# A change to a kernel

A Trainium2 kernel in raw Bass. Each change is traced through the code before it is run; then its result is given, and at the end why.

## The inputs

From the reference program:

~~~python
D_MODEL = 1024
BATCH = 1
SEQ = 512
DEPTH = 2
HEAD_DIM = 128
N_Q_HEADS = D_MODEL // HEAD_DIM
N_KV_HEADS = N_Q_HEADS // 4
W_ATT = N_Q_HEADS * HEAD_DIM
W_KV = N_KV_HEADS * HEAD_DIM
W_SC = D_MODEL
SC_WIDTH = 3
W_CF = D_MODEL
CF_WIDTH = 31
GRID_W = 64
Q_BLOCK = 128
ROPE_THETA = 10000.0
RMS_EPS = 1e-6
LN_EPS = 1e-5
SPLITS = (W_SC, W_SC, W_SC, W_SC,
          W_ATT, W_KV, W_KV, W_ATT,
          W_CF, W_CF, W_CF,
          D_MODEL, D_MODEL, D_MODEL)
P_IN = sum(SPLITS)
kernel_name = "hybrid_conv_gqa_conformer_encoder"
_drawn_inputs = setup_inputs
def setup_inputs(seed: int = 0) -> dict:
    key = jax.random.key(seed)
    ks = jax.random.split(key, 16)
    f32 = jnp.float32
    L, D = DEPTH, D_MODEL
    def nrm(k, shape, scale):
        return jax.random.normal(k, shape, f32) * scale
    return {
        "x": nrm(ks[0], (BATCH, SEQ, D), 1.0),
        "norm_pre": 1.0 + nrm(ks[1], (L, D), 0.05),
        "norm_post": 1.0 + nrm(ks[2], (L, D), 0.05),
        "w_in": nrm(ks[3], (L, D, P_IN), D ** -0.5),
        "conv_a_w": nrm(ks[4], (L, SC_WIDTH, W_SC), SC_WIDTH ** -0.5),
        "q_norm": 1.0 + nrm(ks[5], (L, HEAD_DIM), 0.05),
        "k_norm": 1.0 + nrm(ks[6], (L, HEAD_DIM), 0.05),
        "conv_c_w": nrm(ks[7], (L, CF_WIDTH, W_CF), CF_WIDTH ** -0.5),
        "conv_c_b": nrm(ks[8], (L, W_CF), 0.02),
        "ln_c_g": 1.0 + nrm(ks[9], (L, W_CF), 0.05),
        "ln_c_b": nrm(ks[10], (L, W_CF), 0.02),
        "w_out_a": nrm(ks[11], (L, W_SC, D), W_SC ** -0.5),
        "w_out_b": nrm(ks[12], (L, W_ATT, D), W_ATT ** -0.5),
        "w_out_c": nrm(ks[13], (L, W_CF, D), W_CF ** -0.5),
        "w_o": nrm(ks[14], (L, D, D), D ** -0.5),
    }
def setup_inputs(seed=0):
    import zlib
    import numpy as np
    out = dict(_drawn_inputs(seed))
    spreads = {}
    factors = {'q_norm': 8.0, 'k_norm': 8.0, 'ln_c_b': 4.606}
    for name, (base, spread) in spreads.items():
        noise = np.random.default_rng([zlib.crc32(name.encode()), seed]).standard_normal(out[name].shape)
        drawn = base * np.exp(spread * noise) if base else spread * noise
        out[name] = __import__('jax').numpy.asarray(drawn.astype(out[name].dtype))
    for name, factor in factors.items():
        out[name] = (out[name] * factor).astype(out[name].dtype)
    return out
~~~

## The kernel

This version passes the check below. Parts that the changes do not touch are left out, as marked.

~~~python
from contextlib import ExitStack
import numpy as np
import concourse.bass as bass
from concourse import mybir
from concourse.alu_op_type import AluOpType as ALU
F32 = mybir.dt.float32
F32R = mybir.dt.float32r
ACT = mybir.ActivationFunctionType
AX_X = mybir.AxisListType.X
P = 128
D = 1024
SEQ = 512
DEPTH = 2
KC = D // P
TB = SEQ // P
HEADS = KC
KV_HEADS = 2
GROUP = HEADS // KV_HEADS
TAPS_A, TAPS_C = 3, 31
PAD_A, PAD_C = TAPS_A // 2, TAPS_C // 2
RMS_EPS, LN_EPS = 1e-6, 1e-5
SCALE = float(P) ** -0.5
GRID_W, THETA = 64, 10000.0
SPLIT_NAMES = ("a_b", "a_c", "a_x", "a_g", "q", "k", "v", "b_g", "c_u", "c_v", "c_g", "m_a", "m_b", "m_c")
SPLIT_BLOCKS = (KC, KC, KC, KC, HEADS, KV_HEADS, KV_HEADS, KC, KC, KC, KC, KC, KC, KC)
FIRST_BLOCK = {n: sum(SPLIT_BLOCKS[:i]) for i, n in enumerate(SPLIT_NAMES)}
UNIT_TILES = ("q", "a_c", "a_x", "a_b", "a_g", "b_g", "c_v", "c_u")
UT = len(UNIT_TILES)
GROUP_SLABS = 2 + GROUP * UT
GROUP_USES = TB + GROUP * UT
SLAB_A = KV_HEADS * GROUP_SLABS
USE_A = KV_HEADS * GROUP_USES
SLAB_B, USE_B = SLAB_A + 2 * KC, USE_A + 2 * KC
SLAB_G, USE_G = SLAB_B + 2 * KC, USE_B + 2 * KC
SLAB_C, USE_C = SLAB_G + KC, USE_G + KC
SLAB_O, USE_O = SLAB_C + 2 * KC, USE_C + 2 * KC
QUARTERS = 4
LAYER_SLABS = SLAB_O + KC
LAYER_USES = USE_O + QUARTERS * TB
BANKS = 4
LAYER_TURNS = LAYER_USES // BANKS
PC_C = 0
PC_BIAS = PC_C + (KC + 1) * TAPS_C
PC_A = PC_BIAS + KC + 1
PC_LNG = PC_A + KC * TAPS_A
PC_LNB = PC_LNG + KC
PC_GQ = PC_LNB + KC
PC_GK = PC_GQ + 1
PC_N = PC_GK + 1
# ... lines 50 to 64 left out
def encoder_kernel(nc, x, slabs, params, pre_gain, post_gain, ident, rot, cos, sin, residual, out):
    with ExitStack() as ctx:
        def sb(name, shape, dt=F32, where=ctx):
            return where.enter_context(nc.sbuf_tensor(name, shape, dt))
        def sem(name):
            return ctx.enter_context(nc.semaphore(name))
        h_hi, h_lo = sb("h_hi", [P, KC, SEQ], F32R), sb("h_lo", [P, KC, SEQ], F32R)
        with ExitStack() as p1_time:
            p1_hi, p1_lo = (sb(n, [P, KC, SEQ], F32R, p1_time) for n in ("p1_hi", "p1_lo"))
        alt_hi, alt_lo = sb("alt_hi", [P, 2, KC, P], F32R), sb("alt_lo", [P, 2, KC, P], F32R)
        sb("p1_rest", [P, KC, SEQ])
        p2_hi, p2_lo = sb("p2_hi", [P, KC, SEQ], F32R), sb("p2_lo", [P, KC, SEQ], F32R)
        cc = sb("cc", [P, KC + 1, SEQ])
        xres = cc[:, 1:KC + 1, :].rearrange("p (t a) n -> p t (a n)", t=TB)
        raw = sb("raw", [P, 2, KC, P])
        w_hi, w_lo = sb("w_hi", [P, 2, KC, P], F32R), sb("w_lo", [P, 2, KC, P], F32R)
        with ExitStack() as attention_time:
# ... lines 82 to 84 left out
            pt_hi, pt_lo = (sb(n, [P, 2, SEQ], F32R, attention_time) for n in ("pt_hi", "pt_lo"))
            g_hi, g_lo = (sb(n, [P, SEQ], F32R, attention_time) for n in ("g_hi", "g_lo"))
            r_hi, r_lo = (sb(n, [P, SEQ], F32R, attention_time) for n in ("r_hi", "r_lo"))
            rope1, rope2 = (sb(n, [P, SEQ], F32, attention_time) for n in ("rope1", "rope2"))
        k_raw = probs[:, 0, :].rearrange("p (t n) -> p t n", t=TB)
        k_junk = probs[:, 1, 0:P]
        with ExitStack() as y_time:
            y = sb("y", [P, KC, SEQ], F32, y_time)
            sq = sb("sq", [P, KC, SEQ], F32, y_time)
        xn = sb("xn", [P, 2, D])
        junk = sb("junk", [P, 2 * D])
        yo = sb("yo", [P, TB, D])
        rot_f = sb("attention_rest", [P, 2 * SEQ])[:, 0:P]
# ... lines 98 to 100 left out
        gpre, gpost = sb("gpre", [P, D]), sb("gpost", [P, D])
# ... lines 102 to 109 left out
        ident_sb, rot_r = sb("ident_sb", [P, P]), sb("rot_r", [P, P], F32R)
        mean_w = sb("mean_w", [P, P])
# ... lines 112 to 118 left out
        mx, nb, rs, ri = (sb(n, [P, TB]) for n in ("mx", "nb", "rs", "ri"))
        bank = [ctx.enter_context(nc.psum_tensor(f"bank{i}", [P, SEQ], F32)) for i in range(BANKS)]
        ps_s, ps_t, ps_o, ps_c = (ctx.enter_context(nc.psum_tensor(n, [P, SEQ], F32)) for n in ("ps_s", "ps_t", "ps_o", "ps_c"))
        const_ld, saved, store = sem("const_ld"), sem("saved"), sem("store")
        xr_ld = [sem(f"xr_ld{t}") for t in range(TB)]
        pre_ld, post_ld = sem("pre_ld"), sem("post_ld")
        slab_ld = [sem(f"slab_ld{i}") for i in range(2)]
        hi_ready, lo_ready = sem("hi_ready"), sem("lo_ready")
# ... lines 127 to 129 left out
        rot_ready, par_ld, taps_ready = sem("rot_ready"), sem("par_ld"), sem("taps_ready")
# ... lines 131 to 139 left out
        b_tanh, b_val, b_hi, b_lo = (sem(n) for n in ("b_tanh", "b_val", "b_hi", "b_lo"))
        a_conv, a_tanh, a_val, a_hi, a_lo = (
            sem(n) for n in ("a_conv", "a_tanh", "a_val", "a_hi", "a_lo"))
        c_step, c_ready = sem("c_step"), sem("c_ready")
        m_tanh, m_val, y_ready, y_hi, y_lo = (sem(n) for n in ("m_tanh", "m_val", "y_ready", "y_hi", "y_lo"))
        ln_mean, ln_xc, ln_sq, ln_var, ln_sd, ln_r = (sem(n) for n in ("ln_mean", "ln_xc", "ln_sq", "ln_var", "ln_sd", "ln_r"))
        n_z, n_n, n_t, n_s, g_t, n_v, n_hi, n_lo = (
            sem(n) for n in ("n_z", "n_n", "n_t", "n_s", "g_t", "n_v", "n_hi", "n_lo"))
        o_sq, o_ss, o_ms, o_r, o_scaled = (sem(n) for n in ("o_sq", "o_ss", "o_ms", "o_r", "o_scaled"))
        def free_at(turns, b):
            return turns + b // BANKS + 1
        def taken_at(turns, b):
            return turns + b // BANKS + 2
        block = ctx.enter_context(nc.Block())
        @block.sync
        def _(sp):
            with sp.Fori(0, DEPTH * LAYER_SLABS // 2) as n2:
                for s in range(2):
                    sp.wait_ge(lo_ready, n2 * 2 + s + 1)
                    sp.dma_start(raw[:, s, :, :], slabs[n2, s]).then_inc(slab_ld[s], 16)
        @block.gpsimd
        def _(pool):
            pool.memset(ones[:], 1.0).then_inc(setup, 1)
            pool.memset(mean_w[:], 1.0 / D).then_inc(setup, 1)
            pool.memset(half_neg[:], -0.5).then_inc(setup, 1)
            pool.memset(ln_eps[:], LN_EPS).then_inc(setup, 1)
            pool.memset(upad[:], 0.0).then_inc(setup, 1)
            pool.memset(axpad[:], 0.0).then_inc(setup, 1)
            pool.memset(rs[:, 0:1], 0.0).then_inc(lo_ready, 2)
            pool.memset(rs[:, 1:2], 0.0).then_inc(mm_done, 2)
            pool.memset(rs[:, 2:3], 0.0).then_inc(c_ready, 1)
            for b in range(BANKS):
                pool.memset(mx[:, b:b + 1], 0.0).then_inc(taken[b], 1)
            pool.wait_ge(setup, 6)
            def lo(base, s, hi_to=w_hi, lo_to=w_lo):
                pool.wait_ge(hi_ready, base + s + 1)
                pool.tensor_tensor(lo_to[:, s % 2], raw[:, s % 2], hi_to[:, s % 2].bitcast(F32), ALU.subtract)\
                    .then_inc(lo_ready, 1)
            def power(ready, value, out, ms, done):
                pool.wait_ge(ready, value)
                pool.tensor_tensor(out, ms, half_neg[:, 0:out.shape[1]], ALU.pow).then_inc(done, 1)
            with pool.Fori(0, DEPTH) as l:
                for t in range(TB):
                    if t == 2:
                        for s in range(2):
                            lo(l * LAYER_SLABS, s)
                    power(x_ms, l * TB + t + 1, rx[:, t:t + 1], ms_x[:, t:t + 1], x_r)
                with pool.Fori(0, KV_HEADS) as g:
                    for s in range(2):
                        lo(l * LAYER_SLABS + g * GROUP_SLABS + 2, s)
                    power(k_ms, l * KV_HEADS + g + 1, rk[:], ms_k[:], k_r)
                    with pool.Fori(0, GROUP) as i:
                        base = l * LAYER_SLABS + g * GROUP_SLABS + i * UT + 2
                        u = l * HEADS + g * GROUP + i
                        for s in range(2, UT + 2):
                            lo(base, s)
                            if s == 2:
                                power(q_ms, u + 1, rq[:], ms_q[:], q_r)
                with pool.Fori(0, (SLAB_O - SLAB_A) // 2) as j:
                    for s in range(2):
                        lo(l * LAYER_SLABS + SLAB_A + 2 + j * 2, s)
                for q in range(1, QUARTERS):
                    for s in range(2):
                        hl = (w_hi, w_lo) if q % 2 == 0 else (alt_hi, alt_lo)
                        lo(l * LAYER_SLABS + SLAB_O + 2 * q, s, *hl)
                for t in range(TB):
                    power(o_ms, l * TB + t + 1, ro[:, t:t + 1], ms_o[:, t:t + 1], o_r)
        @block.scalar
        def _(act):
            for t in range(TB):
                act.dma_start(xres[:, t, :], x[t * P:(t + 1) * P, :]).then_inc(xr_ld[t], 16)
            act.dma_start(gpre[:], pre_gain[0].broadcast_to((P, D))).then_inc(pre_ld, 16)
            act.dma_start(ident_sb[:], ident).then_inc(const_ld, 16)
            act.dma_start(rot_f, rot).then_inc(const_ld, 16)
            act.dma_start(cos_sb[:], cos).then_inc(const_ld, 16)
            act.dma_start(sin_sb[:], sin).then_inc(const_ld, 16)
            act.dma_start(par[:], params[0]).then_inc(par_ld, 16)
            act.wait_ge(const_ld, 4 * 16)
            act.activation(rot_r[:], rot_f, ACT.Copy).then_inc(rot_ready, 1)
            def hi(base, s, use, hi_to=w_hi):
                act.wait_ge(slab_ld[s % 2], base * 8 + (s // 2 + 1) * 16)
                act.wait_ge(mm_done, use + (s - 1))
                act.activation(hi_to[:, s % 2], raw[:, s % 2], ACT.Copy).then_inc(hi_ready, 1)
            with act.Fori(0, DEPTH) as l:
                for t in range(TB):
                    if t == 2:
# ... lines 226 to 228 left out
                    if t:
                        act.wait_ge(x_sq, l * TB + t)
                    act.activation(junk[:, 0:D], xres[:, t, :], ACT.Square, accum_out=ss_x[:, t:t + 1]).then_inc(x_sq, 1)
                act.dma_start(residual.rearrange("(t p) n -> p t n", p=P), xres).then_inc(saved, 16)
                act.wait_ge(par_ld, l * 16 + 16)
                for n in range(2 * TB):
                    t, half = n // 2, n % 2
# ... lines 236 to 239 left out
                with act.Fori(0, KV_HEADS) as g:
                    base = l * LAYER_SLABS + g * GROUP_SLABS
                    use = l * LAYER_USES + g * GROUP_USES + 2
                    kg = l * KV_HEADS + g
                    for t in range(TB):
                        act.wait_ge(mm_done, use + t + 1)
                        if t == TB - 1:
                            hi(base + 2, 0, use + TB + 1)
                            hi(base + 2, 1, use + TB)
                        if t:
                            act.wait_ge(k_sq, kg * TB + t)
# ... lines 251 to 253 left out
                    def unit(i, first):
                        base = l * LAYER_SLABS + g * GROUP_SLABS + i * UT + 2
                        use = l * LAYER_USES + g * GROUP_USES + i * UT + TB + 2
                        turns = l * LAYER_TURNS + g * (GROUP_USES // BANKS) + i * (UT // BANKS) + 1
                        u = l * HEADS + g * GROUP + i
                        j = g * GROUP + i
                        rope = kg * (GROUP + 1) + i + 1
                        def exps(t):
                            act.wait_ge(s_nb, u * TB + t + 1)
                            act.activation(probs[:, t, :], ps_s[:], ACT.Exp, bias=nb[:, t:t + 1],
                                           scale=srq[:, t:t + 1], accum_out=rs[:, t:t + 1]).then_inc(s_exp, 1)
                        def pt_part(t):
                            act.wait_ge(pt_tr, u * TB + t + 1)
                            if t >= 2:
                                act.wait_ge(pv_done, u * TB + t - 1)
                            act.activation(pt_hi[:, t % 2, :], ps_t[:], ACT.Copy).then_inc(pt_hi_ready, 1)
                        if first:
                            act.wait_ge(k_tr, kg + 1)
                            act.activation(g_hi[:], ps_t[:], ACT.Copy, scale=par[:, PC_GK:PC_GK + 1]).then_inc(g_hi_ready, 1)
                        hi(base, 2, use)
                        if first:
                            act.wait_ge(roped, rope)
                            act.activation(k_hi[:], rope1[:], ACT.Copy).then_inc(r_hi_ready, 1)
                        act.activation(g_hi[:], bank[0][:], ACT.Copy, scale=par[:, PC_GQ:PC_GQ + 1]).then_inc(g_hi_ready, 1)
                        act.activation(val[:], bank[0][:], ACT.Square).then_inc(q_sq, 1)
                        hi(base, 3, use)
                        act.activation(ac_sb[:], bank[1][:], ACT.Copy).then_inc(taken[1], 1)
                        act.wait_ge(roped, rope + 1)
                        act.activation(r_hi[:], rope1[:], ACT.Copy).then_inc(r_hi_ready, 1)
                        hi(base, 4, use)
                        exps(0)
                        exps(1)
                        hi(base, 5, use)
                        exps(2)
                        exps(3)
                        hi(base, 6, use)
                        act.activation(gate[:], bank[0][:], ACT.Tanh, scale=0.5).then_inc(a_tanh, 1)
                        pt_part(0)
                        hi(base, 7, use)
                        pt_part(1)
                        act.wait_ge(taken[0], taken_at(turns, 4))
                        act.activation(gate[:], bank[1][:], ACT.Tanh, scale=0.5).then_inc(b_tanh, 1)
                        act.wait_ge(a_val, u + 1)
                        act.activation(p1_hi[:, j, :], val[:], ACT.Copy, scale=0.5).then_inc(a_hi, 1)
                        pt_part(2)
                        hi(base, 8, use)
                        act.wait_ge(taken[1], taken_at(turns, 5))
                        act.activation(gate[:], bank[2][:], ACT.Tanh, scale=0.5).then_inc(taken[2], 1)
                        pt_part(3)
                        hi(base, 9, use)
                        act.wait_ge(b_val, u + 1)
                        act.activation(p2_hi[:, j, :], bval[:], ACT.Copy, scale=0.5).then_inc(b_hi, 1)
# ... lines 306 to 308 left out
                def gates(stage_slab, stage_use, squares=False):
                    with act.Fori(0, KC // 2) as jj:
                        base = l * LAYER_SLABS + stage_slab + jj * 4
                        use = l * LAYER_USES + stage_use + jj * 4 + 2
                        turns = l * LAYER_TURNS + stage_use // BANKS + jj
                        for s in range(2):
                            hi(base, 2 * s + 2, use)
                            act.wait_ge(taken[(2 * s + 3) % BANKS], taken_at(turns, 2 * s - 1))
                            act.activation(gate[:], bank[2 * s][:], ACT.Tanh, scale=0.5).then_inc(taken[2 * s], 1)
                            if squares:
                                act.wait_ge(ln_xc, l * KC + jj * 2 + s + 1)
                                act.activation(sq[:, jj * 2 + s, :], cc[:, jj * 2 + s + 1, :], ACT.Square).then_inc(ln_sq, 1)
                            hi(base, 2 * s + 3, use)
                gates(SLAB_A, USE_A)
                act.dma_start(gpost[:], post_gain[l].broadcast_to((P, D))).then_inc(post_ld, 16)
                act.dma_start(gpre[:], pre_gain[l + 1].broadcast_to((P, D))).then_inc(pre_ld, 16)
                gates(SLAB_B, USE_B, True)
                act.wait_ge(ln_var, l + 1)
# ... lines 327 to 347 left out
                for q in range(QUARTERS):
                    if q + 1 < QUARTERS:
                        for s in range(2):
                            hi(base + 2 * q + 2, s, use + q * TB + 1 - s, alt_hi if q % 2 == 0 else w_hi)
                    for t in range(TB):
                        act.wait_ge(mm_done, use + q * TB + t + 1)
                        if q or t:
                            act.wait_ge(o_sq, (l * QUARTERS + q) * TB + t)
# ... lines 356 to 358 left out
            for t in range(TB):
                act.wait_ge(x_ready, DEPTH * TB + t + 1)
                act.dma_start(out[t * P:(t + 1) * P, :], xres[:, t, :]).then_inc(store, 16)
            act.wait_ge(store, TB * 16)
        @block.tensor
        def _(pe):
            pe.wait_ge(setup, 6)
            pe.wait_ge(const_ld, 4 * 16)
            pe.wait_ge(rot_ready, 1)
            def product(out, k, hi_a, lo_a, hi_b, lo_b, first, last):
                pe.matmul(out, hi_a, hi_b, start=first, stop=False)
                pe.matmul(out, hi_a, lo_b, start=False, stop=False)
                return pe.matmul(out, lo_a, hi_b, start=False, stop=last)
            def half_tile(slab, s, turns, b, act_hi, act_lo, part, ready=None):
                out = bank[b % BANKS][:]
                if part == 0:
                    pe.wait_ge(lo_ready, slab + s + 3)
                    pe.wait_ge(taken[b % BANKS], free_at(turns, b))
                if ready:
                    pe.wait_ge(*ready)
                for k in range(part * KC // 2, (part + 1) * KC // 2):
                    mm = product(out, k, w_hi[:, s % 2, k, :], w_lo[:, s % 2, k, :], act_hi[:, k, :], act_lo[:, k, :],
                                 k == 0, k == KC - 1)
                if part == 1:
                    mm.then_inc(mm_done, 1)
            def tile(slab, s, turns, b, act_hi=h_hi, act_lo=h_lo):
                half_tile(slab, s, turns, b, act_hi, act_lo, 0)
                half_tile(slab, s, turns, b, act_hi, act_lo, 1)
            with pe.Fori(0, DEPTH) as l:
# ... lines 388 to 398 left out
                with pe.Fori(0, KV_HEADS) as g:
# ... lines 400 to 404 left out
                    for t in range(TB):
                        pe.wait_ge(taken[t], free_at(turns, t))
                        ts = slice(t * P, (t + 1) * P)
                        for k in range(KC):
                            mm = product(bank[t][:, 0:2 * P], k, h_hi[:, k, ts], h_lo[:, k, ts], w_hi[:, :, k, :],
                                         w_lo[:, :, k, :], k == 0, k == KC - 1)
                        mm.then_inc(mm_done, 1)
                    def rotate(n):
                        pe.wait_ge(g_lo_ready, n)
                        pe.matmul(ps_t[:], rot_r[:], g_hi[:], start=True, stop=False)
                        pe.matmul(ps_t[:], rot_r[:], g_lo[:], start=False, stop=True).then_inc(rot_done, 1)
                    def unit(i, first):
                        base = l * LAYER_SLABS + g * GROUP_SLABS + i * UT + 2
                        turns = l * LAYER_TURNS + g * (GROUP_USES // BANKS) + i * (UT // BANKS) + 1
                        u = l * HEADS + g * GROUP + i
                        rope = kg * (GROUP + 1) + i + 1
                        def part(s, n):
                            half_tile(base, s, turns, s, h_hi, h_lo, n)
                        def scores(t):
                            pe.wait_ge(r_lo_ready, rope + 1)
                            ts = slice(t * P, (t + 1) * P)
                            if t == 0:
                                pe.wait_ge(q_ms, u + 1)
                            else:
                                pe.wait_ge(s_exp, u * TB + t)
                            product(ps_s[:], 0, r_hi[:, ts], r_lo[:, ts], k_hi[:], k_lo[:], True, True).then_inc(s_done, 1)
                        def turn(b):
                            if b == 0:
                                pe.wait_ge(p_ready, u * TB + TB)
                            else:
                                pe.wait_ge(pt_lo_ready, u * TB + b)
                            for t in range(TB):
                                mm = pe.transpose(ps_t[:, t * P:(t + 1) * P], probs[:, t, b * P:(b + 1) * P], ident_sb[:])
                            mm.then_inc(pt_tr, 1)
                        def pv(b):
                            pe.wait_ge(pt_lo_ready, u * TB + b + 1)
                            product(ps_o[:], b, v_hi[:, b, :], v_lo[:, b, :], pt_hi[:, b % 2, :], pt_lo[:, b % 2, :],
                                    b == 0, b == TB - 1).then_inc(pv_done, 1)
# ... lines 443 to 450 left out
                            pe.wait_ge(rope1_ready, kg + 1)
                            rotate(rope)
                        part(1, 0)
                        pe.wait_ge(q_sq, u + 1)
                        for t in range(TB):
                            mm = pe.matmul(ps_s[:, t:t + 1], val[:, t * P:(t + 1) * P], ones[:], start=True, stop=True)
                        mm.then_inc(q_ss, 1)
                        part(1, 1)
                        rotate(rope + 1)
                        part(2, 0)
                        part(2, 1)
# ... lines 462 to 486 left out
                def projection(slab_at, use_at, ready, value, in_hi, in_lo):
                    with pe.Fori(0, KC // 2) as jj:
                        base = l * LAYER_SLABS + slab_at + jj * 4
                        turns = l * LAYER_TURNS + use_at // BANKS + jj
                        for s in range(2):
                            tile(base, 2 * s, turns, 2 * s)
                            half_tile(base, 2 * s + 1, turns, 2 * s + 1, in_hi, in_lo, 0, (ready, value - KC // 2))
                            half_tile(base, 2 * s + 1, turns, 2 * s + 1, in_hi, in_lo, 1, (ready, value))
                projection(SLAB_A, USE_A, a_lo, l * KC + KC, p1_hi, p1_lo)
                pe.wait_ge(c_ready, l * (KC + 1) + KC + 2)
                for j in range(KC):
                    mm = pe.matmul(ps_o[:], mean_w[:], cc[:, j + 1, :], start=j == 0, stop=j == KC - 1)
                mm.then_inc(ln_mean, 1)
                projection(SLAB_B, USE_B, b_lo, l * KC + KC, p2_hi, p2_lo)
                pe.wait_ge(ln_sq, l * KC + KC)
                for j in range(KC):
                    mm = pe.matmul(ps_s[:], mean_w[:], sq[:, j, :], start=j == 0, stop=j == KC - 1)
                mm.then_inc(ln_var, 1)
                with pe.Fori(0, 2) as jj:
                    for c in range(KC // 2):
                        tile(l * LAYER_SLABS + SLAB_G + jj * 4, c, l * LAYER_TURNS + USE_G // BANKS + jj, c)
# ... lines 508 to 510 left out
                for q in range(QUARTERS):
                    o_hi, o_lo = (w_hi, w_lo) if q % 2 == 0 else (alt_hi, alt_lo)
                    pe.wait_ge(lo_ready, base + 2 * q + 1 + 3)
                    for t in range(TB):
                        pe.wait_ge(taken[t], free_at(turns, q * TB + t))
                        ts = slice(t * P, (t + 1) * P)
                        for k in range(KC):
                            if q == 0 and t == 0:
                                pe.wait_ge(y_lo, l * KC + k + 1)
                            mm = product(bank[t][:, 0:2 * P], k, p2_hi[:, k, ts], p2_lo[:, k, ts], o_hi[:, :, k, :],
                                         o_lo[:, :, k, :], k == 0, k == KC - 1)
                        mm.then_inc(mm_done, 1)
        @block.vector
        def _(dve):
            dve.wait_ge(setup, 6)
            dve.wait_ge(const_ld, 4 * 16)
            for t in range(TB):
                dve.wait_ge(xr_ld[t], 16)
                dve.memset(ri[:, t:t + 1], 0.0).then_inc(x_ready, 1)
            def minus(out, full, scale, hi_part, done):
                return dve.scalar_tensor_tensor(out, full, scale, hi_part.bitcast(F32), ALU.mult, ALU.subtract)\
                    .then_inc(done, 1)
            def conv_c(n, chunk, turns):
                first = n * TAPS_C
                dve.tensor_scalar(ctap[:], par[:, PC_C:PC_C + (KC + 1) * TAPS_C]
                                  .rearrange("p (c t) -> p c t", t=TAPS_C)[:, chunk, :], 0.5, None, ALU.mult)\
                    .then_inc(taps_ready, 1)
                dve.tensor_scalar(cbias[:], par[:, bass.ds(chunk + PC_BIAS, 1)], 1.0, None, ALU.mult)\
                    .then_inc(taps_ready, 1)
                for m in range(TAPS_C):
                    source = upad[:, m:m + SEQ]
                    w = ctap[:, m:m + 1]
                    if m == 0:
                        dve.wait_ge(taken[BANKS - 1], free_at(turns, 0))
                        dve.wait_ge(taps_ready, n * 2 + 2)
                        dve.wait_ge(c_ready, n + 1)
                        dve.tensor_scalar(ps_c[:], source, w, cbias[:], ALU.mult, ALU.add).then_inc(c_step, 1)
                    elif m == 1:
                        dve.tensor_scalar(acc1[:], source, w, None, ALU.mult).then_inc(c_step, 1)
                    else:
                        to = (ps_c if m % 2 == 0 else acc1)[:]
                        dve.wait_ge(c_step, first + m - 1)
                        dve.scalar_tensor_tensor(to, source, w, to, ALU.mult, ALU.add).then_inc(c_step, 1)
                    yield
                dve.wait_ge(c_step, first + TAPS_C)
                dve.tensor_tensor(cc[:, chunk, :], ps_c[:], acc1[:], ALU.add).then_inc(c_ready, 1)
            with dve.Fori(0, DEPTH) as l:
                def normed(t):
                    dve.wait_ge(x_sq, l * TB + t + 1)
                    dve.tensor_scalar(ms_x[:, t:t + 1], ss_x[:, t:t + 1], 1.0 / D, RMS_EPS, ALU.mult, ALU.add).then_inc(x_ms, 1)
                    if t == 0:
                        dve.wait_ge(pre_ld, l * 16 + 16)
                    dve.wait_ge(x_r, l * TB + t + 1)
                    if t >= 2:
                        dve.wait_ge(x_tr, l * 2 * TB + 2 * (t - 1))
                    dve.scalar_tensor_tensor(xn[:, t % 2, :], xres[:, t, :], rx[:, t:t + 1], gpre[:], ALU.mult, ALU.mult)\
                        .then_inc(xn_ready, 1)
# ... lines 568 to 576 left out
                    if half == 1 and t + 2 < TB:
                        normed(t + 2)
                with dve.Fori(0, KV_HEADS) as g:
                    dve.wait_ge(saved, l * 16 + 16)
                    kg = l * KV_HEADS + g
                    for t in range(TB):
                        dve.wait_ge(v_hi_ready, kg * TB + t + 1)
# ... lines 584 to 593 left out
                    def rope(source, gain, n, squared, done):
                        dve.wait_ge(g_hi_ready, n)
                        if squared is not None:
                            dve.wait_ge(q_sq, squared)
                            dve.wait_ge(r_lo_ready, n - 1)
                        minus(g_lo[:], source, gain, g_hi[:], g_lo_ready)
                        dve.scalar_tensor_tensor(rope1[:], source, gain, cos_sb[:], ALU.mult, ALU.mult).then_inc(done, 1)
                    def rope_end(n, one, value, lo_to, hi_to):
                        dve.wait_ge(rot_done, n)
                        dve.tensor_tensor(rope2[:], ps_t[:], sin_sb[:], ALU.mult).then_inc(rope2_ready, 1)
                        dve.wait_ge(rope2_ready, n)
                        dve.wait_ge(one, value)
                        dve.tensor_tensor(rope1[:], rope1[:], rope2[:], ALU.add).then_inc(roped, 1)
                        dve.wait_ge(r_hi_ready, n)
                        dve.wait_ge(roped, n)
                        dve.tensor_tensor(lo_to[:], rope1[:], hi_to[:].bitcast(F32), ALU.subtract).then_inc(r_lo_ready, 1)
# ... lines 610 to 616 left out
                        def taps(n):
                            for _ in range(n):
                                next(conv, None)
                        def softmax_max(t):
                            dve.wait_ge(s_done, u * TB + t + 1)
                            dve.tensor_reduce(mx[:, t:t + 1], ps_s[:], AX_X, ALU.max).then_inc(s_max, 1)
                            if t == 0:
                                dve.wait_ge(q_r, u + 1)
                                dve.tensor_scalar(srq[:], rq[:], SCALE, None, ALU.mult).then_inc(q_sr, 1)
                                dve.wait_ge(q_sr, u + 1)
                            dve.wait_ge(s_max, u * TB + t + 1)
                            dve.tensor_scalar(nb[:, t:t + 1], mx[:, t:t + 1], srq[:, t:t + 1], -1.0, ALU.mult, ALU.mult)\
                                .then_inc(s_nb, 1)
                        def softmax_end(t):
                            dve.wait_ge(s_exp, u * TB + t + 1)
                            dve.reciprocal(ri[:, t:t + 1], rs[:, t:t + 1]).then_inc(s_ri, 1)
                            dve.wait_ge(s_ri, u * TB + t + 1)
                            dve.tensor_scalar(probs[:, t, :], probs[:, t, :], ri[:, t:t + 1], None, ALU.mult).then_inc(p_ready, 1)
                        def pt_rest(t):
                            dve.wait_ge(pt_hi_ready, u * TB + t + 1)
                            dve.tensor_tensor(pt_lo[:, t % 2, :], ps_t[:], pt_hi[:, t % 2, :].bitcast(F32), ALU.subtract)\
                                .then_inc(pt_lo_ready, 1)
# ... lines 639 to 711 left out
                    unit(0, True)
                    with dve.Fori(1, GROUP) as i:
                        unit(i, False)
                for _ in conv_c(l * (KC + 1) + KC, KC, l * LAYER_TURNS + USE_A // BANKS):
                    pass
                def merged(use_at, n):
                    with dve.Fori(0, KC // 2) as jj:
                        use = l * LAYER_USES + use_at + jj * 4 + 2
                        turns = l * LAYER_TURNS + use_at // BANKS + jj
                        for s in range(2):
                            j = jj * 2 + s
                            if n == 1:
                                dve.wait_ge(ln_mean, l + 1)
                                dve.tensor_tensor(cc[:, j + 1, :], cc[:, j + 1, :], ps_o[:], ALU.subtract).then_inc(ln_xc, 1)
                            dve.wait_ge(taken[2 * s], taken_at(turns, 2 * s))
                            dve.wait_ge(mm_done, use + 2 * s + 2)
                            to = y[:, j, :] if n == 0 else bval[:]
                            dve.scalar_tensor_tensor(to, gate[:], 1.0, bank[2 * s + 1][:], ALU.add, ALU.mult)\
                                .then_inc(taken[2 * s + 1], 1)
                            if n:
                                dve.wait_ge(taken[2 * s + 1], taken_at(turns, 2 * s + 1))
                                dve.tensor_tensor(y[:, j, :], y[:, j, :], bval[:], ALU.add).then_inc(y_ready, 1)
                                dve.wait_ge(y_ready, l * 2 * KC + (n - 1) * KC + jj * 2 + s + 1)
                            if n == 2:
                                dve.tensor_scalar(p2_hi[:, j, :], y[:, j, :], 0.5, None, ALU.mult).then_inc(y_hi, 1)
                                dve.wait_ge(y_hi, l * KC + jj * 2 + s + 1)
                                minus(p2_lo[:, j, :], y[:, j, :], 0.5, p2_hi[:, j, :], y_lo)
                merged(USE_A, 0)
                merged(USE_B, 1)
                dve.wait_ge(ln_sd, l + 1)
                dve.reciprocal(acc1[:], val[:]).then_inc(ln_r, 1)
                dve.wait_ge(ln_r, l + 1)
                dve.wait_ge(ln_xc, l * KC + KC)
                def layer_normed(c):
                    n = l * KC + c
                    dve.tensor_tensor(cc[:, c + 1, :], cc[:, c + 1, :], acc1[:], ALU.mult).then_inc(n_z, 1)
                    dve.wait_ge(n_z, n + 1)
                    dve.tensor_scalar(cc[:, c + 1, :], cc[:, c + 1, :], par[:, PC_LNG + c:PC_LNG + c + 1],
                                      par[:, PC_LNB + c:PC_LNB + c + 1], ALU.mult, ALU.add).then_inc(n_n, 1)
# ... lines 751 to 787 left out
def rope_tables():
    n_freq = P // 4
    inv_freq = (np.float32(THETA) ** (-np.arange(n_freq, dtype=np.float32) / np.float32(n_freq))).astype(np.float32)
    tokens = np.arange(SEQ)
    pos = np.stack([tokens // GRID_W, tokens % GRID_W]).astype(np.float32)
    angle = (inv_freq[None, :, None] * pos[:, None, :]).astype(np.float32)
    angle = np.repeat(angle[:, None], 2, axis=1).reshape(P, SEQ)
    return np.cos(angle).astype(np.float32), np.sin(angle).astype(np.float32)
def rotation():
    quarter = P // 4
    r = np.zeros((P, P), np.float32)
    for m in range(P):
        if m // quarter % 2 == 0:
            r[m + quarter, m] = -1.0
        else:
            r[m - quarter, m] = 1.0
    return r
def kernel(**inputs):
# ... lines 806 to 831 left out
    args = [nc.dram_tensor(n, v.shape, F32, kind="ExternalInput").ap() for n, v in arrays.items()]
    residual = nc.dram_tensor("residual", (SEQ, D), F32).ap()
    out = nc.dram_tensor("out", (SEQ, D), F32, kind="ExternalOutput").ap()
# ... lines 835 to 838 left out
~~~

## The check

Each version is built for the chip and then run in the instruction-level simulator with its race detector on. The run must end, and the outputs must be finite and agree with the reference within bounds. A version can fail by a data race, a semaphore race, a deadlock, NaN or inf, wrong values, a read of memory that it has not written, or a refusal by the build. The simulator fills memory that was never written with NaN and refuses most reads of bytes that still belong to an earlier tile. The race detector takes semaphore waits and drains, with what follows from them, as order. Queue order serves between TensorE's matmuls and transposes, except in the row-tile case below; on another engine it does not order a compute instruction's write after an earlier compute instruction's read, whatever the distance. It also counts as data races, when nothing orders them, two engines on one PSUM bank and 32-partition quadrant, reads included; two matmuls from different row tiles of one tiling mode into one bank and quadrant; and two Pool instructions in which different Q7 cores both read or both write the same 16 partitions, the cores being counted from each operand's start partition. A wait on an engine's compute instruction covers its earlier compute instructions. Most reads of SBUF or PSUM bytes last written under another tensor's name are refused, padding included.

## Change 1, to the kernel above

~~~diff
--- before.py
+++ after.py
@@ -75,6 +75,7 @@
         sb("p1_rest", [P, KC, SEQ])
         p2_hi, p2_lo = sb("p2_hi", [P, KC, SEQ], F32R), sb("p2_lo", [P, KC, SEQ], F32R)
         cc = sb("cc", [P, KC + 1, SEQ])
+        c_sum = cc[:, 0, :]
         xres = cc[:, 1:KC + 1, :].rearrange("p (t a) n -> p t (a n)", t=TB)
         raw = sb("raw", [P, 2, KC, P])
         w_hi, w_lo = sb("w_hi", [P, 2, KC, P], F32R), sb("w_lo", [P, 2, KC, P], F32R)
@@ -88,9 +89,10 @@
             rope1, rope2 = (sb(n, [P, SEQ], F32, attention_time) for n in ("rope1", "rope2"))
         k_raw = probs[:, 0, :].rearrange("p (t n) -> p t n", t=TB)
         k_junk = probs[:, 1, 0:P]
+        first_hi, first_lo = (a[:].rearrange("p a (b n) -> p (a b) n", n=P) for a in (pt_hi, pt_lo))
         with ExitStack() as y_time:
             y = sb("y", [P, KC, SEQ], F32, y_time)
-            sq = sb("sq", [P, KC, SEQ], F32, y_time)
+            sq = sb("sq", [P, 2, SEQ], F32, y_time)
         xn = sb("xn", [P, 2, D])
         junk = sb("junk", [P, 2 * D])
         yo = sb("yo", [P, TB, D])
@@ -119,7 +121,7 @@
         mx, nb, rs, ri = (sb(n, [P, TB]) for n in ("mx", "nb", "rs", "ri"))
         bank = [ctx.enter_context(nc.psum_tensor(f"bank{i}", [P, SEQ], F32)) for i in range(BANKS)]
         ps_s, ps_t, ps_o, ps_c = (ctx.enter_context(nc.psum_tensor(n, [P, SEQ], F32)) for n in ("ps_s", "ps_t", "ps_o", "ps_c"))
-        const_ld, saved, store = sem("const_ld"), sem("saved"), sem("store")
+        const_ld, ident_ld, rot_ld, saved, store = sem("const_ld"), sem("rot_ld"), sem("ident_ld"), sem("saved"), sem("store")
         xr_ld = [sem(f"xr_ld{t}") for t in range(TB)]
         pre_ld, post_ld = sem("pre_ld"), sem("post_ld")
         slab_ld = [sem(f"slab_ld{i}") for i in range(2)]
@@ -140,9 +142,10 @@
         b_tanh, b_val, b_hi, b_lo = (sem(n) for n in ("b_tanh", "b_val", "b_hi", "b_lo"))
         a_conv, a_tanh, a_val, a_hi, a_lo = (
             sem(n) for n in ("a_conv", "a_tanh", "a_val", "a_hi", "a_lo"))
-        c_step, c_ready = sem("c_step"), sem("c_ready")
+        c_step, c_ready, c_summed = sem("c_step"), sem("c_ready"), sem("c_summed")
         m_tanh, m_val, y_ready, y_hi, y_lo = (sem(n) for n in ("m_tanh", "m_val", "y_ready", "y_hi", "y_lo"))
-        ln_mean, ln_xc, ln_sq, ln_var, ln_sd, ln_r = (sem(n) for n in ("ln_mean", "ln_xc", "ln_sq", "ln_var", "ln_sd", "ln_r"))
+        ln_mean, ln_xc, ln_sq, ln_sum, ln_var, ln_sd, ln_r = (
+            sem(n) for n in ("ln_mean", "ln_xc", "ln_sq", "ln_sum", "ln_var", "ln_sd", "ln_r"))
         n_z, n_n, n_t, n_s, g_t, n_v, n_hi, n_lo = (
             sem(n) for n in ("n_z", "n_n", "n_t", "n_s", "g_t", "n_v", "n_hi", "n_lo"))
         o_sq, o_ss, o_ms, o_r, o_scaled = (sem(n) for n in ("o_sq", "o_ss", "o_ms", "o_r", "o_scaled"))
@@ -171,9 +174,13 @@
             for b in range(BANKS):
                 pool.memset(mx[:, b:b + 1], 0.0).then_inc(taken[b], 1)
             pool.wait_ge(setup, 6)
-            def lo(base, s, hi_to=w_hi, lo_to=w_lo):
+            pool.wait_ge(rot_ld, 16)
+            pool.tensor_copy(rot_r[:], rot_f).then_inc(rot_ready, 1)
+            def lo(base, s, hi_part=None, to=None):
+                if to is None:
+                    hi_part, to = w_hi[:, s % 2], w_lo[:, s % 2]
                 pool.wait_ge(hi_ready, base + s + 1)
-                pool.tensor_tensor(lo_to[:, s % 2], raw[:, s % 2], hi_to[:, s % 2].bitcast(F32), ALU.subtract)\
+                pool.tensor_tensor(to, raw[:, s % 2], hi_part.bitcast(F32), ALU.subtract)\
                     .then_inc(lo_ready, 1)
             def power(ready, value, out, ms, done):
                 pool.wait_ge(ready, value)
@@ -185,8 +192,8 @@
                             lo(l * LAYER_SLABS, s)
                     power(x_ms, l * TB + t + 1, rx[:, t:t + 1], ms_x[:, t:t + 1], x_r)
                 with pool.Fori(0, KV_HEADS) as g:
-                    for s in range(2):
-                        lo(l * LAYER_SLABS + g * GROUP_SLABS + 2, s)
+                    lo(l * LAYER_SLABS + g * GROUP_SLABS + 2, 0, first_hi, first_lo)
+                    lo(l * LAYER_SLABS + g * GROUP_SLABS + 2, 1)
                     power(k_ms, l * KV_HEADS + g + 1, rk[:], ms_k[:], k_r)
                     with pool.Fori(0, GROUP) as i:
                         base = l * LAYER_SLABS + g * GROUP_SLABS + i * UT + 2
@@ -200,7 +207,7 @@
                         lo(l * LAYER_SLABS + SLAB_A + 2 + j * 2, s)
                 for q in range(1, QUARTERS):
                     for s in range(2):
-                        hl = (w_hi, w_lo) if q % 2 == 0 else (alt_hi, alt_lo)
+                        hl = (None, None) if q % 2 == 0 else (alt_hi[:, s], alt_lo[:, s])
                         lo(l * LAYER_SLABS + SLAB_O + 2 * q, s, *hl)
                 for t in range(TB):
                     power(o_ms, l * TB + t + 1, ro[:, t:t + 1], ms_o[:, t:t + 1], o_r)
@@ -208,18 +215,17 @@
         def _(act):
             for t in range(TB):
                 act.dma_start(xres[:, t, :], x[t * P:(t + 1) * P, :]).then_inc(xr_ld[t], 16)
-            act.dma_start(gpre[:], pre_gain[0].broadcast_to((P, D))).then_inc(pre_ld, 16)
-            act.dma_start(ident_sb[:], ident).then_inc(const_ld, 16)
-            act.dma_start(rot_f, rot).then_inc(const_ld, 16)
+                if t == 0:
+                    act.dma_start(rot_f, rot).then_inc(rot_ld, 16)
+                    act.dma_start(gpre[:], pre_gain[0].broadcast_to((P, D))).then_inc(pre_ld, 16)
+                    act.dma_start(ident_sb[:], ident).then_inc(ident_ld, 16)
             act.dma_start(cos_sb[:], cos).then_inc(const_ld, 16)
             act.dma_start(sin_sb[:], sin).then_inc(const_ld, 16)
             act.dma_start(par[:], params[0]).then_inc(par_ld, 16)
-            act.wait_ge(const_ld, 4 * 16)
-            act.activation(rot_r[:], rot_f, ACT.Copy).then_inc(rot_ready, 1)
-            def hi(base, s, use, hi_to=w_hi):
+            def hi(base, s, use, to=None):
                 act.wait_ge(slab_ld[s % 2], base * 8 + (s // 2 + 1) * 16)
                 act.wait_ge(mm_done, use + (s - 1))
-                act.activation(hi_to[:, s % 2], raw[:, s % 2], ACT.Copy).then_inc(hi_ready, 1)
+                act.activation(w_hi[:, s % 2] if to is None else to, raw[:, s % 2], ACT.Copy).then_inc(hi_ready, 1)
             with act.Fori(0, DEPTH) as l:
                 for t in range(TB):
                     if t == 2:
@@ -243,8 +249,9 @@
                     kg = l * KV_HEADS + g
                     for t in range(TB):
                         act.wait_ge(mm_done, use + t + 1)
+                        if t == 0:
+                            hi(base + 2, 0, use + 1, first_hi)
                         if t == TB - 1:
-                            hi(base + 2, 0, use + TB + 1)
                             hi(base + 2, 1, use + TB)
                         if t:
                             act.wait_ge(k_sq, kg * TB + t)
@@ -317,7 +324,8 @@
                             act.activation(gate[:], bank[2 * s][:], ACT.Tanh, scale=0.5).then_inc(taken[2 * s], 1)
                             if squares:
                                 act.wait_ge(ln_xc, l * KC + jj * 2 + s + 1)
-                                act.activation(sq[:, jj * 2 + s, :], cc[:, jj * 2 + s + 1, :], ACT.Square).then_inc(ln_sq, 1)
+                                act.wait_ge(ln_sum, l * (KC + 1) + jj * 2 + 1)
+                                act.activation(sq[:, s, :], cc[:, jj * 2 + s + 1, :], ACT.Square).then_inc(ln_sq, 1)
                             hi(base, 2 * s + 3, use)
                 gates(SLAB_A, USE_A)
                 act.dma_start(gpost[:], post_gain[l].broadcast_to((P, D))).then_inc(post_ld, 16)
@@ -348,7 +356,7 @@
                 for q in range(QUARTERS):
                     if q + 1 < QUARTERS:
                         for s in range(2):
-                            hi(base + 2 * q + 2, s, use + q * TB + 1 - s, alt_hi if q % 2 == 0 else w_hi)
+                            hi(base + 2 * q + 2, s, use + q * TB + 1 - s, alt_hi[:, s] if q % 2 == 0 else None)
                     for t in range(TB):
                         act.wait_ge(mm_done, use + q * TB + t + 1)
                         if q or t:
@@ -363,21 +371,22 @@
         @block.tensor
         def _(pe):
             pe.wait_ge(setup, 6)
-            pe.wait_ge(const_ld, 4 * 16)
-            pe.wait_ge(rot_ready, 1)
+            pe.wait_ge(ident_ld, 16)
             def product(out, k, hi_a, lo_a, hi_b, lo_b, first, last):
                 pe.matmul(out, hi_a, hi_b, start=first, stop=False)
                 pe.matmul(out, hi_a, lo_b, start=False, stop=False)
                 return pe.matmul(out, lo_a, hi_b, start=False, stop=last)
-            def half_tile(slab, s, turns, b, act_hi, act_lo, part, ready=None):
+            def half_tile(slab, s, turns, b, act_hi, act_lo, part, ready=None, slab_hi=None, slab_lo=None):
                 out = bank[b % BANKS][:]
+                if slab_hi is None:
+                    slab_hi, slab_lo = w_hi[:, s % 2], w_lo[:, s % 2]
                 if part == 0:
                     pe.wait_ge(lo_ready, slab + s + 3)
                     pe.wait_ge(taken[b % BANKS], free_at(turns, b))
                 if ready:
                     pe.wait_ge(*ready)
                 for k in range(part * KC // 2, (part + 1) * KC // 2):
-                    mm = product(out, k, w_hi[:, s % 2, k, :], w_lo[:, s % 2, k, :], act_hi[:, k, :], act_lo[:, k, :],
+                    mm = product(out, k, slab_hi[:, k, :], slab_lo[:, k, :], act_hi[:, k, :], act_lo[:, k, :],
                                  k == 0, k == KC - 1)
                 if part == 1:
                     mm.then_inc(mm_done, 1)
@@ -410,6 +419,7 @@
                                          w_lo[:, :, k, :], k == 0, k == KC - 1)
                         mm.then_inc(mm_done, 1)
                     def rotate(n):
+                        pe.wait_ge(rot_ready, 1)
                         pe.wait_ge(g_lo_ready, n)
                         pe.matmul(ps_t[:], rot_r[:], g_hi[:], start=True, stop=False)
                         pe.matmul(ps_t[:], rot_r[:], g_lo[:], start=False, stop=True).then_inc(rot_done, 1)
@@ -419,7 +429,8 @@
                         u = l * HEADS + g * GROUP + i
                         rope = kg * (GROUP + 1) + i + 1
                         def part(s, n):
-                            half_tile(base, s, turns, s, h_hi, h_lo, n)
+                            own = (first_hi, first_lo) if first and s == 0 else (None, None)
+                            half_tile(base, s, turns, s, h_hi, h_lo, n, None, *own)
                         def scores(t):
                             pe.wait_ge(r_lo_ready, rope + 1)
                             ts = slice(t * P, (t + 1) * P)
@@ -451,11 +462,14 @@
                             pe.wait_ge(rope1_ready, kg + 1)
                             rotate(rope)
                         part(1, 0)
+                        if first:
+                            part(1, 1)
                         pe.wait_ge(q_sq, u + 1)
                         for t in range(TB):
                             mm = pe.matmul(ps_s[:, t:t + 1], val[:, t * P:(t + 1) * P], ones[:], start=True, stop=True)
                         mm.then_inc(q_ss, 1)
-                        part(1, 1)
+                        if not first:
+                            part(1, 1)
                         rotate(rope + 1)
                         part(2, 0)
                         part(2, 1)
@@ -493,15 +507,11 @@
                             half_tile(base, 2 * s + 1, turns, 2 * s + 1, in_hi, in_lo, 0, (ready, value - KC // 2))
                             half_tile(base, 2 * s + 1, turns, 2 * s + 1, in_hi, in_lo, 1, (ready, value))
                 projection(SLAB_A, USE_A, a_lo, l * KC + KC, p1_hi, p1_lo)
-                pe.wait_ge(c_ready, l * (KC + 1) + KC + 2)
-                for j in range(KC):
-                    mm = pe.matmul(ps_o[:], mean_w[:], cc[:, j + 1, :], start=j == 0, stop=j == KC - 1)
-                mm.then_inc(ln_mean, 1)
+                pe.wait_ge(c_summed, (l + 1) * (KC + 1))
+                pe.matmul(ps_o[:], mean_w[:], c_sum, start=True, stop=True).then_inc(ln_mean, 1)
                 projection(SLAB_B, USE_B, b_lo, l * KC + KC, p2_hi, p2_lo)
-                pe.wait_ge(ln_sq, l * KC + KC)
-                for j in range(KC):
-                    mm = pe.matmul(ps_s[:], mean_w[:], sq[:, j, :], start=j == 0, stop=j == KC - 1)
-                mm.then_inc(ln_var, 1)
+                pe.wait_ge(ln_sum, (l + 1) * (KC + 1))
+                pe.matmul(ps_s[:], mean_w[:], c_sum, start=True, stop=True).then_inc(ln_var, 1)
                 with pe.Fori(0, 2) as jj:
                     for c in range(KC // 2):
                         tile(l * LAYER_SLABS + SLAB_G + jj * 4, c, l * LAYER_TURNS + USE_G // BANKS + jj, c)
@@ -523,7 +533,6 @@
         @block.vector
         def _(dve):
             dve.wait_ge(setup, 6)
-            dve.wait_ge(const_ld, 4 * 16)
             for t in range(TB):
                 dve.wait_ge(xr_ld[t], 16)
                 dve.memset(ri[:, t:t + 1], 0.0).then_inc(x_ready, 1)
@@ -554,6 +563,8 @@
                     yield
                 dve.wait_ge(c_step, first + TAPS_C)
                 dve.tensor_tensor(cc[:, chunk, :], ps_c[:], acc1[:], ALU.add).then_inc(c_ready, 1)
+                dve.wait_ge(c_ready, n + 2)
+                dve.tensor_tensor(c_sum, c_sum, cc[:, chunk, :], ALU.add).then_inc(c_summed, 1)
             with dve.Fori(0, DEPTH) as l:
                 def normed(t):
                     dve.wait_ge(x_sq, l * TB + t + 1)
@@ -577,6 +588,7 @@
                     if half == 1 and t + 2 < TB:
                         normed(t + 2)
                 with dve.Fori(0, KV_HEADS) as g:
+                    dve.wait_ge(const_ld, 2 * 16)
                     dve.wait_ge(saved, l * 16 + 16)
                     kg = l * KV_HEADS + g
                     for t in range(TB):
@@ -712,22 +724,23 @@
                     unit(0, True)
                     with dve.Fori(1, GROUP) as i:
                         unit(i, False)
-                for _ in conv_c(l * (KC + 1) + KC, KC, l * LAYER_TURNS + USE_A // BANKS):
-                    pass
-                def merged(use_at, n):
-                    with dve.Fori(0, KC // 2) as jj:
+                def merged(use_at, n, conv=None):
+                    def two_chunks(jj):
                         use = l * LAYER_USES + use_at + jj * 4 + 2
                         turns = l * LAYER_TURNS + use_at // BANKS + jj
                         for s in range(2):
                             j = jj * 2 + s
                             if n == 1:
-                                dve.wait_ge(ln_mean, l + 1)
                                 dve.tensor_tensor(cc[:, j + 1, :], cc[:, j + 1, :], ps_o[:], ALU.subtract).then_inc(ln_xc, 1)
                             dve.wait_ge(taken[2 * s], taken_at(turns, 2 * s))
                             dve.wait_ge(mm_done, use + 2 * s + 2)
                             to = y[:, j, :] if n == 0 else bval[:]
                             dve.scalar_tensor_tensor(to, gate[:], 1.0, bank[2 * s + 1][:], ALU.add, ALU.mult)\
                                 .then_inc(taken[2 * s + 1], 1)
+                            if n == 1:
+                                dve.wait_ge(ln_sq, l * KC + jj * 2 + s + 1)
+                                dve.wait_ge(ln_sum, l * (KC + 1) + jj * 2 + s + 1)
+                                dve.tensor_tensor(c_sum, c_sum, sq[:, s, :], ALU.add).then_inc(ln_sum, 1)
                             if n:
                                 dve.wait_ge(taken[2 * s + 1], taken_at(turns, 2 * s + 1))
                                 dve.tensor_tensor(y[:, j, :], y[:, j, :], bval[:], ALU.add).then_inc(y_ready, 1)
@@ -736,7 +749,17 @@
                                 dve.tensor_scalar(p2_hi[:, j, :], y[:, j, :], 0.5, None, ALU.mult).then_inc(y_hi, 1)
                                 dve.wait_ge(y_hi, l * KC + jj * 2 + s + 1)
                                 minus(p2_lo[:, j, :], y[:, j, :], 0.5, p2_hi[:, j, :], y_lo)
-                merged(USE_A, 0)
+                            for _ in range(TAPS_C // (KC // 2) + 1 if conv else 0):
+                                next(conv, None)
+                    if conv:
+                        for jj in range(KC // 2):
+                            two_chunks(jj)
+                    else:
+                        with dve.Fori(0, KC // 2) as jj:
+                            two_chunks(jj)
+                merged(USE_A, 0, conv_c(l * (KC + 1) + KC, KC, l * LAYER_TURNS + USE_A // BANKS))
+                dve.wait_ge(ln_mean, l + 1)
+                dve.memset(c_sum, 0.0).then_inc(ln_sum, 1)
                 merged(USE_B, 1)
                 dve.wait_ge(ln_sd, l + 1)
                 dve.reciprocal(acc1[:], val[:]).then_inc(ln_r, 1)
~~~

### Trace

1. Hunks in order.
- `c_sum = cc[:, 0, :]` names chunk 0 of `cc`.
- `first_hi`/`first_lo` view `pt_hi`/`pt_lo` as [P, 8, 128]. `sq` shrinks from 8 chunks to 2.
- Semaphores `ident_ld`, `rot_ld`, `c_summed` and `ln_sum` are added.
- Pool now writes `rot_r`. `lo` and `hi` take explicit targets.
- The first unit slab of each group goes to `first_hi`/`first_lo`, and its `hi` moves from t == 3 to t == 0.
- Start DMAs are reordered. `const_ld` drops to two DMAs.
- ACT squares go to `sq[:, s]` under an `ln_sum` wait.
- PE start waits change, `half_tile` takes slab operands, and `rotate` waits on `rot_ready`.
- `part(1, 1)` moves earlier in a first unit.
- The mean and variance matmuls each become one matmul on `c_sum`.
- DVE adds the running sums, moves the `const_ld` and `ln_mean` waits, clears `c_sum`, and interleaves the last convolution with `merged(USE_A, 0)`.

2. Semaphore names. `ident_ld, rot_ld` are built from `sem("rot_ld"), sem("ident_ld")`. The strings are crossed, but each Python variable is used consistently: the rot DMA increments `rot_ld` and Pool waits on it; the ident DMA increments `ident_ld` and PE waits on it. Each carries one DMA and one wait of 16. Harmless.

3. `const_ld` now counts cos and sin, and the wait is 32, the full total. The Trainium skill's DMA page says only the full increment proves the data landed, and this wait asks for it. DVE reads `cos_sb` and `sin_sb` only inside the group loop after the wait. `ident_sb` is read by PE after `ident_ld`.

4. Does `rot_f` lose its bytes before Pool copies them? It lies in `attention_rest`, placed after `xn` 8 KiB, `junk` 8 KiB and `yo` 16 KiB, at 32 KiB into the shared region. Part of the attention layout is left out; a late attention tile such as `rope1` shares the bytes. `xn` and `junk` do not reach 32 KiB. Attention tiles are first written after h exists, which needs DVE `wait_ge(x_r, ...)`, a Pool increment issued after the rot copy. A wait on an engine's compute instruction covers its earlier compute instructions, so the copy is over. Pool reads F32 and writes F32R in SBUF, as its `lo` subtraction already writes F32R. `rotate` waits for `rot_ready` before reading `rot_r`.

5. First unit slab into `pt_hi`. The merge `p a (b n) -> p (a b) n` gives 2*4 = 8 chunks of 128 with strides 512 and 128, which is regular. `hi(base + 2, 0, use + 1, first_hi)` waits `mm_done >= use + 1 - 1`, after `mm_done >= use + 1` was already met at t = 0. For g = 1 that is a PE matmul after all of group 0's units, so every `pv` read of `pt_hi`/`pt_lo` is done, and those PE reads waited on `pt_lo_ready`, hence on DVE's `pt_rest`. Pool's write of `first_lo` follows `hi_ready`, hence the same chain.

6. For l = 1, g = 0 the bytes may be `yo` of layer 0. ACT squares the new `xres` at layer start, and those tiles come from DVE's final update; the wait is in a left-out line. PE also reads h made from that result, and `mm_done` leads to ACT, so the earlier DVE reads of `yo` are covered through PE.

7. Does the early `hi` hang? It needs slab base+2. SP waits for `lo_ready` that includes the K slab's `lo` (count starts at 2), which is done since the K/V tile ran. Pool does first `lo` 0, then `lo` 1, then `k_ms`. `hi` 1 at t = 3 waits `mm_done >= use + 4`, so all four K/V tiles have finished with `w_hi[:, 1]`. It does not depend on `k_ms`. No cycle.

8. Unit tile 0 reads `first_hi`/`first_lo` after `lo_ready >= base + 3`. `hi(base, 2, use)` writes `w_hi[:, 0]` after tile 0. `pt_part(0)` overwrites `pt_hi` only after `pt_tr`, a PE increment. The PE turns need `p_ready`, hence scores, which `scores` orders behind `r_lo_ready` for rope + 1, after `rotate(rope + 1)` and thus after tile 0. The overwrite is ordered. All accesses are under the name `pt_hi`. Later units use `w_hi[:, 0]` filled by `hi(base, 8)`, slot 0: agrees.

9. `part(1, 1)` earlier: it needs only slab 1 and bank 1, obtained in `part(1, 0)`. ACT reads bank 1 after `hi(base, 3, use)`, which waits `use + 2`. The `mm_done` order is unchanged. No deadlock.

10. `c_sum` values. Chunk 0 of a layer writes `cc[:, 0, :]`, then adds it to itself. The sum is right if chunk 0's taps and bias are zero. The constants reserve KC + 1 sets and the old mean used only `cc[:, j + 1, :]`, so chunk 0 is a dummy; the packing is left out. With zero taps and a finite `upad`, zeroed at setup, the value is 0 and 0+0 starts the sum. Layer 1 overwrites the old sum in the same way. `xres` covers chunks 1..8, so residual data do not touch it.

11. Same-engine hazards on `c_sum`. Before each add DVE waits `c_ready >= n + 2`; initial 1 plus n + 1 convolutions gives exactly n + 2. That increment is newer than the previous add, so it covers both. Layer 0 ends at `c_summed` 9, layer 1 at 18; PE waits `(l + 1) * 9`.

12. Layer 1 chunk 0 overwrites `c_sum` after PE's variance read: DVE waited `ln_sd`, which ACT raises after `ln_var`. Ordered.

13. Clearing. DVE waits `ln_mean >= l + 1`, then memsets, `ln_sum` = 9l + 1. PE has read, and the old adds are behind `c_summed`. The removed `ln_mean` wait in `merged` is replaced by this earlier one, so `ps_o` is ready for every subtraction.

14. Variance trips. j = 0: DVE waits `ln_sq` 1 and `ln_sum` 1, adds, `ln_sum` 2. j = 3 (jj = 1, s = 1): waits 4, becomes 5. j = 7: waits 8, becomes 9. Layer 1's `ln_sum` is offset by 9. PE waits 9, 18.

15. Is slot `sq[:, s]` reused too early? For j = 2, ACT waits `ln_sum >= 3`: memset plus adds 0 and 1. For j = 3 it also waits 3, covering add 1, the last reader of slot 1. For j = 6 it waits 7. Ordered. Deadlock question: ACT at j = 2 needs add 1, which needs `ln_sq` 2, raised already, and PE tile 3, whose slab was converted by `hi(base, 3)`. DVE at j = 2 subtracts first, then needs ACT's Tanh, which precedes the square. It closes.

16. Interleaved last convolution. `TAPS_C // 4 + 1` = 8 steps per chunk; 32 `next` calls finish 31 yields plus the tail at the fourth chunk, within 64. The `taken[3] >= turns + 1` wait was already met before stage A; DVE's own later increment only raises it. `merged` n = 0 writes `y` and reads `gate` and a bank, while the convolution uses `ps_c`, `acc1`, `upad`. `y` overlays attention tiles, but its write waits `mm_done` of a stage A tile, so PE's attention reads are over.

17. PE waits `c_summed` only after projection A; DVE's stage A needs only projection A. ACT finishes gates A independently. No cycle. Four extra semaphores give no sign of reaching the limit; SBUF shrinks or stays.

18. Forecast: no fault on the printed lines. The riskiest new access is ACT's early write into `pt_hi` at group 1, closed by `act.wait_ge(mm_done, use + t + 1)`; next the `c_sum` start value, resting on the unseen zero packing of chunk 0. A pass is expected.

Verdict before the run: it passes the check (chance of passing: 87 in 100).

### Result

The version passed the check.

## Why change 1 passed

A near version read memory that it had not written, or went out of bounds:

~~~text
RuntimeError: Attempt to read data for sbuf tensor attention_rest (id: 37) accessed memory that's potentially conflicting with
  - rope1 (line 68, 
~~~

From that version to this one:

~~~diff
--- before.py
+++ after.py
@@ -122,5 +122,5 @@
         bank = [ctx.enter_context(nc.psum_tensor(f"bank{i}", [P, SEQ], F32)) for i in range(BANKS)]
         ps_s, ps_t, ps_o, ps_c = (ctx.enter_context(nc.psum_tensor(n, [P, SEQ], F32)) for n in ("ps_s", "ps_t", "ps_o", "ps_c"))
-        const_ld, ident_ld, saved, store = sem("const_ld"), sem("ident_ld"), sem("saved"), sem("store")
+        const_ld, ident_ld, rot_ld, saved, store = sem("const_ld"), sem("rot_ld"), sem("ident_ld"), sem("saved"), sem("store")
         xr_ld = [sem(f"xr_ld{t}") for t in range(TB)]
         pre_ld, post_ld = sem("pre_ld"), sem("post_ld")
@@ -175,4 +175,6 @@
                 pool.memset(mx[:, b:b + 1], 0.0).then_inc(taken[b], 1)
             pool.wait_ge(setup, 6)
+            pool.wait_ge(rot_ld, 16)
+            pool.tensor_copy(rot_r[:], rot_f).then_inc(rot_ready, 1)
             def lo(base, s, hi_part=None, to=None):
                 if to is None:
@@ -215,7 +217,7 @@
                 act.dma_start(xres[:, t, :], x[t * P:(t + 1) * P, :]).then_inc(xr_ld[t], 16)
                 if t == 0:
+                    act.dma_start(rot_f, rot).then_inc(rot_ld, 16)
                     act.dma_start(gpre[:], pre_gain[0].broadcast_to((P, D))).then_inc(pre_ld, 16)
                     act.dma_start(ident_sb[:], ident).then_inc(ident_ld, 16)
-            act.dma_start(rot_f, rot).then_inc(const_ld, 16)
             act.dma_start(cos_sb[:], cos).then_inc(const_ld, 16)
             act.dma_start(sin_sb[:], sin).then_inc(const_ld, 16)
@@ -234,6 +236,4 @@
                         act.wait_ge(x_sq, l * TB + t)
                     act.activation(junk[:, 0:D], xres[:, t, :], ACT.Square, accum_out=ss_x[:, t:t + 1]).then_inc(x_sq, 1)
-                act.wait_ge(const_ld, 3 * 16)
-                act.activation(rot_r[:], rot_f, ACT.Copy).then_inc(rot_ready, 1)
                 act.dma_start(residual.rearrange("(t p) n -> p t n", p=P), xres).then_inc(saved, 16)
                 act.wait_ge(par_ld, l * 16 + 16)
@@ -420,5 +420,5 @@
                         mm.then_inc(mm_done, 1)
                     def rotate(n):
-                        pe.wait_ge(rot_ready, l + 1)
+                        pe.wait_ge(rot_ready, 1)
                         pe.wait_ge(g_lo_ready, n)
                         pe.matmul(ps_t[:], rot_r[:], g_hi[:], start=True, stop=False)
@@ -589,5 +589,5 @@
                         normed(t + 2)
                 with dve.Fori(0, KV_HEADS) as g:
-                    dve.wait_ge(const_ld, 3 * 16)
+                    dve.wait_ge(const_ld, 2 * 16)
                     dve.wait_ge(saved, l * 16 + 16)
                     kg = l * KV_HEADS + g
~~~

The place most easily broken is the lifetime of `rot_f`. It views `attention_rest`, and the message names `rope1` as the tile in potential conflict with those bytes.

The near version put `act.activation(rot_r[:], rot_f, ACT.Copy)` inside `act.Fori(0, DEPTH)`, with `rotate` waiting `rot_ready` for `l + 1`. The rot DMA runs once. Layer 0 writes `rope1`, so the copy at layer 1 reads bytes last written under another name. The message is cut after `rope1` and prints no trip, so layer 1 is the likely trip, from the code.

The passing version runs `pool.tensor_copy(rot_r[:], rot_f)` once, before Pool's layer loop and after `pool.wait_ge(rot_ld, 16)`. `rot_r` has its own tensor, so `pe.wait_ge(rot_ready, 1)` serves both layers.

The first `rope1` write is also ordered after the copy's read. DVE's `normed` waits `x_r`, which Pool raises by `power` after the copy, and a wait on an engine's compute instruction covers its earlier compute instructions.

The deciding rule is the stated check: most reads of SBUF or PSUM bytes last written under another tensor's name are refused, the copy at layer 1 among them. On a chip the near version's second copy would take `rope1` data as the rotation matrix (not run).

The trace in hindsight. The forecast was right. Step 4 decided it: `rot_f` is read once, before any attention tile, and `x_r` orders the overwrite. The message confirms its inference that `rope1` shares the bytes.

Step 17 is false twice. "ACT finishes gates A independently": `gates` waits `taken[(2 * s + 3) % BANKS]`, which DVE raises in `merged`. "DVE's stage A needs only projection A": it also waits `taken[2 * s]`, raised by ACT's Tanh. No cycle follows from these.

Steps 4 and 6 leaned on left-out lines for the attention layout and the `yo` order; step 10 leaned on the unseen packing of chunk 0. The pass settles these doubts for the check only.

To carry over. When a one-time load lives in bytes that later tiles reuse, check that every read of it, on every trip of the layer loop, comes before the first overwrite, and that a wait orders that overwrite after the read.
